# A change to a kernel

A Trainium2 kernel in Tile for eight cores. Each change is traced through the code before it is run; then its result is given, and at the end why.

## The inputs

From the reference program:

~~~python
D_MODEL = 1024
BATCH = 1
SEQ = 512
DEPTH = 2
CHUNK = 64
N_HEADS_M = 4
DH_M = 256
W_M = N_HEADS_M * DH_M
CONV_W = 4
N_HEADS_A = 8
DH_A = 128
W_A = N_HEADS_A * DH_A
N_HEADS_IDX = 8
DH_IDX = 64
IDX_W_SCALE = (N_HEADS_IDX ** -0.5) * (DH_IDX ** -0.5)
TOPK_MAX = 256
Q_BLOCK = 128
D_FF = 2816
ROPE_THETA = 10000.0
EPS = 1e-6
NEG = -1e30
FORGET_BIAS_LO = 3.0
FORGET_BIAS_HI = 6.0
SPLITS = (W_M, W_M, W_M, W_M, N_HEADS_M, N_HEADS_M, W_A, DH_A, DH_A,
          N_HEADS_IDX * DH_IDX, N_HEADS_IDX, DH_IDX, D_MODEL, D_MODEL)
N_IN = sum(SPLITS)
OFF_F = 4 * W_M + N_HEADS_M
kernel_name = 'hybrid_mlstm_dsa_sandwich_block'
_drawn_inputs = setup_float32
def setup_float32(seed: int = 0) -> dict:
    key = jax.random.key(0)
    ks = jax.random.split(key, 16)
    def nrm(k, shape, scale):
        return jax.random.normal(k, shape, jnp.float32) * scale
    def gain(k, shape):
        return 1.0 + 0.05 * jax.random.normal(k, shape, jnp.float32)
    b_in = nrm(ks[6], (DEPTH, N_IN), 0.02)
    b_in = b_in.at[:, OFF_F:OFF_F + N_HEADS_M].add(
        jnp.linspace(FORGET_BIAS_LO, FORGET_BIAS_HI, N_HEADS_M, dtype=jnp.float32))
    return {
        'x': nrm(ks[0], (BATCH, SEQ, D_MODEL), 1.0),
        'norm_mix_pre': gain(ks[1], (DEPTH, D_MODEL)),
        'norm_mix_post': gain(ks[2], (DEPTH, D_MODEL)),
        'norm_ffn_pre': gain(ks[3], (DEPTH, D_MODEL)),
        'norm_ffn_post': gain(ks[4], (DEPTH, D_MODEL)),
        'w_in': nrm(ks[5], (DEPTH, D_MODEL, N_IN), D_MODEL ** -0.5),
        'b_in': b_in,
        'conv_qk': nrm(ks[7], (DEPTH, CONV_W, 2 * W_M), CONV_W ** -0.5),
        'norm_mlstm_head': gain(ks[8], (DEPTH, W_M)),
        'norm_idx_k': gain(ks[9], (DEPTH, DH_IDX)),
        'w_branch_mlstm': nrm(ks[10], (DEPTH, W_M, D_MODEL), W_M ** -0.5),
        'w_branch_attn': nrm(ks[11], (DEPTH, W_A, D_MODEL), W_A ** -0.5),
        'w_out': nrm(ks[12], (DEPTH, D_MODEL, D_MODEL), D_MODEL ** -0.5),
        'w_ffn_gate': nrm(ks[13], (DEPTH, D_MODEL, D_FF), D_MODEL ** -0.5),
        'w_ffn_up': nrm(ks[14], (DEPTH, D_MODEL, D_FF), D_MODEL ** -0.5),
        'w_ffn_down': nrm(ks[15], (DEPTH, D_FF, D_MODEL), D_FF ** -0.5),
    }
def setup_float32(seed=0):
    import zlib
    import numpy as np
    out = dict(_drawn_inputs(seed))
    spreads = {}
    factors = {}
    for name, (base, spread) in spreads.items():
        noise = np.random.default_rng([zlib.crc32(name.encode()), seed]).standard_normal(out[name].shape)
        drawn = base * np.exp(spread * noise) if base else spread * noise
        out[name] = __import__('jax').numpy.asarray(drawn.astype(out[name].dtype))
    for name, factor in factors.items():
        out[name] = (out[name] * factor).astype(out[name].dtype)
    return out
def setup_inputs():
    return {k: jnp.asarray(v).astype(jnp.bfloat16) for k, v in setup_float32(0).items()}
~~~

## The kernel

This version passes the check below. Parts that the changes do not touch are left out, as marked.

~~~python
import contextlib
import math
import numpy as np
import ml_dtypes
import concourse.bass as bass
from concourse import mybir
from concourse.replica_groups import get_cc_xor_peer_info
BF = mybir.dt.bfloat16
F32 = mybir.dt.float32
ALU = mybir.AluOpType
ACTF = mybir.ActivationFunctionType
AX = mybir.AxisListType
G8 = [list(range(8))]
S = 512
DEPTH = 2
EPS = 1e-6
NEG = -1e30
OFF_MQ, OFF_MK, OFF_MV, OFF_MO = 0, 1024, 2048, 3072
OFF_IF = 4096
OFF_AQ = 4104
OFF_AK = 5128
OFF_GM = 5968
KVW = 840
IDX_W_SCALE = (8 ** -0.5) * (64 ** -0.5)
C8 = ("core_a", "core_b", "hbm")
CH = [q * 2 + j for j in range(2) for q in range(4)]
def input_shard_spec():
    return {
        "x": (None, C8, None),
        "w_ffn_gate": (None, None, C8),
        "w_ffn_up": (None, None, C8),
        "w_ffn_down": (None, C8, None),
    }
def _rope_table(dim):
    half = dim // 2
    inv = 10000.0 ** (-np.arange(half, dtype=np.float32) / np.float32(half))
    ang = np.arange(S, dtype=np.float32)[:, None] * inv[None, :].astype(np.float32)
    c, s = np.cos(ang).astype(np.float32), np.sin(ang).astype(np.float32)
    return np.concatenate([c, c], 1), np.concatenate([-s, s], 1)
def kernel(tc, ins, outs):
    nc = tc.nc
# ... lines 42 to 46 left out
    eye = np.eye(128, dtype=np.float32)
    f32_np = np.concatenate([
        eye,
        (p[:, None] % 64 == np.arange(64)[None, :]).astype(np.float32),
        np.where(p[:, None] > p[None, :], 1e30, 0.0).astype(np.float32),
        np.roll(eye, 64, axis=0),
    ], 1).astype(np.float32)
    sels = [
        ((p[:, None] // 64 == kh) & (p[:, None] % 64 == hf * 32 + p[None, :] % 32)).astype(np.float32)
        for hf in range(2) for kh in range(2)
    ]
    bf_np = np.concatenate([
        eye, np.full((128, 128), 1.0 / 1024), np.ones((128, 128)), np.full((128, 128), 1.0 / 256),
# ... lines 60 to 62 left out
    NB = bf_np.shape[1]
# ... lines 64 to 82 left out
    ):
        def psum(name, shape=(128, 512)):
            return pp.tile(list(shape), F32, name=name, tag="acc")
        def psum_t(shape, dt, name):
            return pt.tile(shape, dt, name=name, tag="tr")
        def f32w(name, shape=(128, 512)):
            return tp.tile(list(shape), F32, name=name, tag="f32w", bufs=4)
        tiles_of, dgs_of = {}, {}
        def small(name, shape, dt=F32, bufs=2):
            tiles_of[name] = t_ = tp.tile(list(shape), dt, name=name, tag=name, bufs=bufs)
            return t_
        def act_set(name):
            tc.keep_in_program_order(nc.scalar.preload_act_table_set(name))
        def warm(n, w=384):
            for _ in range(n):
                tc.keep_in_program_order(nc.tensor.matmul(idle[:, 0:w], lhsT=EYE, rhs=bc[:, 0:w], start=True, stop=True))
        EXP_SET = "exp_and_others"
        class InOrder:
            def __init__(self):
                self.last = None
            def __getattr__(self, name):
                def issue(*a, **k):
                    with contextlib.ExitStack() as st:
                        if self.last is not None:
                            st.enter_context(tc.issue_after(self.last))
                        r = getattr(nc.gpsimd, name)(*a, **k)
                    self.last = r.ins
                    return r
                return issue
        pool = InOrder()
        MANUAL = {mybir.EngineType.PE, mybir.EngineType.Activation, mybir.EngineType.DVE}
        LN_SET, SILU_SET = "natural_log_exp_and_others", "silu_and_others"
        def exchange(dst, src, pattern, gather, stream):
            with tc.collective(replica_groups=G8, shared_outs=[dst], sems=1, stream=stream) as cc:
                (recv,) = cc.sems
                kw = dict(repeat=pattern) if gather else dict(rearrange=pattern)
                cc.remote_dma_broadcast_einops(dst, src, remote_sem=recv, **kw)
                cc.wait_inc(recv, 16, acquire=[dst])
        def pair_exchange(dst, src, stream):
            with tc.collective(replica_groups=G8, shared_outs=[dst], sems=1, stream=stream) as cc:
                (recv,) = cc.sems
                for arm in tc.SwitchCoreId([mybir.EngineType.Pool], n=128):
                    peer = get_cc_xor_peer_info(arm.logical, 1, node_id_4=arm.node_id_4)
                    cc.remote_dma(dst, src, remote_sem=recv, pid=peer.peer_pid, routing_id=peer.peer_routing_id, dma_engine_mask=peer.peer_dma_mask)
                cc.wait_inc(recv, 16, acquire=[dst])
        def load(dst, src):
            tc.keep_in_program_order(nc.sync.dma_start(out=dst, in_=src))
        def load_cols(dst, src, step):
            for k in range(0, dst.shape[1], step):
                load(dst[:, k:k + step, :], src[:, k:k + step, :])
        x_in = tp.tile([64, 1024], BF, name="x_in", tag="f32w", bufs=4)
        load(x_in[:], ins["x"][0])
        bc = cp.tile([128, NB], BF, name="bc")
        blk = lambda i: bc[:, i * 128:(i + 1) * 128]
        EYE, ONES1024, ONES, ONES256, HEYE = (blk(i) for i in range(5))
        SEL = [[blk(5), blk(6)], [blk(7), blk(8)]]
        ROLL = blk(9)
        CAT, SAT = bc[:, 1280:1792], bc[:, 1792:2304]
        nc.scalar.dma_start(out=bc[:, 0:384], in_=bf_d[:, 0:384])
        idle = pw.tile([128, 512], F32, name="idle", tag="idle")
        grow = cp.tile([64, 128], BF, name="grow")
        rope = cp.tile([128, 384], F32, name="rope")
        CI, SI, CA, SA = rope[:, 0:64], rope[:, 64:128], rope[:, 128:256], rope[:, 256:384]
        nik_all = cp.tile([64, DEPTH, 64], BF, name="nik_all")
        gpid = nc.gpsimd.partition_id()
        for h in range(2):
            pool.dma_start(out=rope[h * 64:(h + 1) * 64, 0:128], in_=rope_d[bass.ds(gpid * 64, 64), 0:128])
        pool.dma_start(out=nik_all[:], in_=ins["norm_idx_k"][:, :].unsqueeze(0).broadcast_to([64, DEPTH, 64]))
        brow = cp.tile([1, DEPTH, KVW + 8], BF, name="brow")
        nc.scalar.dma_start(out=grow[0:16, :], in_=ins["norm_mix_pre"][:, :].rearrange("l (c p) -> (l c) p", p=128))
        fc = cp.tile([128, 448], F32, name="fc")
        EYEF, SELQ, TRIM, SWAP = fc[:, 0:128], fc[:, 128:192], fc[:, 192:320], fc[:, 320:448]
        NORMS = ("norm_mix_pre", "norm_mix_post", "norm_ffn_pre", "norm_ffn_post")
        def indexer_weights(l):
            wl = ins["w_in"][l].rearrange("(k p) c -> p k c", p=128)
            w_kv = wp.tile([128, 8, KVW + 8], BF, name="w_kv")
            load_cols(w_kv[:, :, 256:KVW], wl[:, :, OFF_AK + 256:OFF_AK + KVW], 1)
            load(w_kv[:, :, KVW:KVW + 8], wl[:, :, OFF_IF:OFF_IF + 8])
            return w_kv
        w_kv0 = indexer_weights(0)
        load(brow[:, :, 0:KVW], ins["b_in"][:, OFF_AK:OFF_AK + KVW].unsqueeze(0))
        load(brow[:, :, KVW:KVW + 8], ins["b_in"][:, OFF_IF:OFF_IF + 8].unsqueeze(0))
        ones_row = bc[0:1, 256:384]
        sel = cp.tile([4, 129], F32, name="sel")
        adm = cp.tile([128, 256], F32, name="adm")
        selb = cp.tile([4, 128], BF, name="selb")
        kcs = cp.tile([64, DEPTH, 128], F32, name="kcs")
        NP = 30
        prow = cp.tile([32, 128], BF, name="prow")
        pcol = cp.tile([128, NP], F32, name="pcol")
        gcol = cp.tile([128, 64], F32, name="gcol")
        PR = {}
        epsc = cp.tile([128, 1], F32, name="epsc")
        nc.vector.memset(epsc[:], EPS)
        l16 = cp.tile([128, 1], F32, name="l16")
        nc.vector.memset(l16[:], math.log(16.0))
        leps = cp.tile([128, 1], F32, name="leps")
        nc.vector.memset(leps[:], math.log(EPS / 2))
        ones4 = cp.tile([4, 1], F32, name="ones4")
        nc.vector.memset(ones4[:], 1.0)
        def key_tables(l_, eng):
            n_ = nik_all[:, l_, :]
            eng.tensor_tensor(out=kcs[:, l_, 0:64], in0=CI[0:64], in1=n_, op=ALU.mult)
            eng.tensor_tensor(out=kcs[:, l_, 64:96], in0=SI[0:64, 0:32], in1=n_[:, 32:64], op=ALU.mult)
            eng.tensor_tensor(out=kcs[:, l_, 96:128], in0=SI[0:64, 32:64], in1=n_[:, 0:32], op=ALU.mult)
        pid = nc.sync.partition_id()
        def more_constants():
            load(fc[:, 0:192], f32_d[:, 0:192])
            load(rope[0:64, 128:384], rope_d[bass.ds(pid * 64, 64), 128:384])
        def late_constants(part):
            if part == 0:
                load(sel[:], sel_d[bass.ds(pid, 1), :, :].rearrange("o a b -> (o a) b"))
                for h in range(2):
                    load(adm[h * 64:(h + 1) * 64, :], adm_d[bass.ds(pid, 1), h, :].broadcast_to([64, 256]))
                return
            if part == 1:
                load(bc[:, 1152:NB], bf_d[:, 1152:NB])
                return
            load(nmh[:], ins["norm_mlstm_head"][:, bass.ds(pid * 128, 128)].rearrange("l p -> p l"))
            load(bc[:, 384:1152], bf_d[:, 384:1152])
            load(fc[:, 192:448], f32_d[:, 192:448])
            for i in range(1, 4):
                load(grow[i * 16:(i + 1) * 16, :], ins[NORMS[i]][:, :].rearrange("l (c p) -> (l c) p", p=128))
        def param_rows():
            b_, c_ = ins["b_in"], ins["conv_qk"]
            col_ = bass.ds(pid * 128, 128)
            for l_ in range(DEPTH):
                for a_, nm in enumerate(("mq", "mk", "mv", "mo")):
                    PR[nm, l_, 0] = l_ * 4 + a_
                PR["aq", l_, 0] = 8 + l_
                for a_, nm in enumerate(("gm", "ga")):
                    PR[nm, l_, 0] = 10 + l_ * 2 + a_
                for j_ in range(4):
                    for a_, nm in enumerate(("cq", "ck")):
                        PR[nm, l_, j_] = 14 + l_ * 8 + j_ * 2 + a_
                load(prow[l_ * 4:l_ * 4 + 4, :], b_[l_, 0:4096].rearrange("(a c) -> a c", c=1024)[:, col_])
                load(prow[10 + l_ * 2:12 + l_ * 2, :], b_[l_, OFF_GM:OFF_GM + 2048].rearrange("(a c) -> a c", c=1024)[:, col_])
            load(prow[14:30, :], c_[:, :, :].rearrange("l j (a c) -> (l j a) c", c=1024)[:, col_])
            load(prow[8:10, :], b_[:, bass.ds(OFF_AQ + pid * 128, 128)])
        def param_cols():
            ppr = psum_t([128, NP], BF, "ppr")
            nc.tensor.transpose(ppr[:], prow[0:NP, :], EYE[0:NP, 0:NP])
            nc.scalar.copy(out=pcol[:], in_=ppr[:])
        nmh = cp.tile([128, DEPTH], BF, name="nmh")
        gcol0 = cp.tile([128, 16], F32, name="gcol0")
        def gain_cols(dst, n, copy=nc.vector.tensor_copy):
            pg_ = psum_t([128, n], BF, "pgc")
            nc.tensor.transpose(pg_[:], grow[0:n, :], EYE[0:n, 0:n])
            copy(out=dst[:].rearrange("p (n j q) -> p n j q", j=2, q=4), in_=pg_[:].rearrange("p (n q j) -> p n j q", j=2, q=4))
        def gain(i, l):
            r = i * 16 + l * 8
            src = gcol0 if i == 0 else gcol
            return src[:, r:r + 8].unsqueeze(2).broadcast_to([128, 8, 32])
        def col(*key):
            return pcol[:, PR[key]:PR[key] + 1]
        xT = [ap.tile([128, 8, 32], F32, name=f"xT{hf}") for hf in range(2)]
        px = psum_t([128, 8, 64], BF, "px")
        for kk in range(8):
            nc.tensor.transpose(px[:, kk, :], x_in[:, CH[kk] * 128:(CH[kk] + 1) * 128], EYE[0:64, 0:64])
        for hf in range(2):
            nc.vector.tensor_copy(out=xT[hf][:], in_=px[:, :, hf * 32:(hf + 1) * 32])
        gain_cols(gcol0, 16)
        warm(5, 256)
        def inv_rms(src, hf):
            sq = small(f"sq{hf}", [128, 8, 32], BF, 1)
            nc.scalar.activation(out=sq[:], in_=src, func=ACTF.Square)
            pr = psum_t([128, 32], F32, "pr")
            for kk in range(8):
                nc.tensor.matmul(pr[:], lhsT=ONES1024, rhs=sq[:, kk, :], start=kk == 0, stop=kk == 7)
            ln = small(f"ln{hf}", [128, 32], F32, 1)
            nc.scalar.activation(out=ln[:], in_=pr[:], func=ACTF.Ln, bias=epsc[:])
            rs = small(f"rs{hf}", [128, 32], F32, 1)
            nc.scalar.activation(out=rs[:], in_=ln[:], func=ACTF.Exp, scale=-0.5)
            return rs[:].unsqueeze(1).broadcast_to([128, 8, 32])
        def norm_chain(zT_fn, hf, g_post, g_pre, dst, keep=False):
            if zT_fn is not None:
                zT = zT_fn()
                yield
                zg = small(f"zg{hf}", [128, 8, 32], F32, 1)
                nc.vector.tensor_tensor(out=zg[:], in0=zT, in1=g_post, op=ALU.mult)
                rs = inv_rms(zT, hf)
                nc.vector.tensor_tensor(out=zg[:], in0=zg[:], in1=rs, op=ALU.mult)
                nc.vector.tensor_tensor(out=xT[hf][:], in0=xT[hf][:], in1=zg[:], op=ALU.add)
                yield
            if g_pre is None:
                return
            xg = small(f"xg{hf}", [128, 8, 32], F32, 1)
            (nc.vector if zT_fn is None else nc.gpsimd).tensor_tensor(out=xg[:], in0=xT[hf][:], in1=g_pre, op=ALU.mult)
            rs = inv_rms(xT[hf][:], hf)
            nc.vector.tensor_tensor(out=dst, in0=xg[:], in1=rs, op=ALU.mult)
            if keep:
                nc.vector.tensor_tensor(out=xg[:], in0=xg[:], in1=rs, op=ALU.mult)
        def interleave(gens, order):
            for i_ in order:
                next(gens[i_], None)
            for g_ in gens:
                for _ in g_:
                    pass
        def rope_apply(dst, src, Ct, St, n, d, P0, P1, name, eng=nc.vector):
            h = d // 2
            a = tp.tile([128, n, d], F32, name=f"ra{name}", tag=f"ra{n}_{d}")
            b = tp.tile([128, n, d], F32, name=f"rb{name}", tag=f"rb{n}_{d}")
            P = P1 - P0
            cb = Ct[P0:P1].unsqueeze(1).broadcast_to([P, n, d])
            eng.tensor_tensor(out=a[P0:P1], in0=src, in1=cb, op=ALU.mult)
            s1 = St[P0:P1, 0:h].unsqueeze(1).broadcast_to([P, n, h])
            s2 = St[P0:P1, h:d].unsqueeze(1).broadcast_to([P, n, h])
            eng.tensor_tensor(out=b[P0:P1, :, 0:h], in0=src[:, :, h:d], in1=s1, op=ALU.mult)
            eng.tensor_tensor(out=b[P0:P1, :, h:d], in0=src[:, :, 0:h], in1=s2, op=ALU.mult)
            eng.tensor_tensor(out=dst, in0=a[P0:P1], in1=b[P0:P1], op=ALU.add)
        hT = ap.tile([128, 8, 64], BF, name="hT")
        hTlo = ap.tile([128, 8, 64], BF, name="hTlo")
        def layer_pre(l, hf, h_all, zT_fn=None, g_post=None):
            hp_ = ap.tile([128, 8, 32], BF, name=f"hp{hf}")
            ts = slice(hf * 32, (hf + 1) * 32)
            yield from norm_chain(zT_fn, hf, g_post, gain(0, l), hp_[:], l == 0)
            exchange(h_all[:, hf], hp_[:], "R p k t -> S p R k t", True, f"h{hf}")
            (nc.scalar.copy if l == 0 else nc.vector.tensor_copy)(out=hT[:, :, ts], in_=hp_[:])
            if l == 0:
                nc.vector.tensor_tensor(out=hTlo[:, :, ts], in0=tiles_of[f"xg{hf}"][:], in1=hp_[:], op=ALU.subtract)
        def gathered(name):
            return ap.tile([128, 2, 8, 8, 32], BF, name=name, tag="h_all")
        act_set(LN_SET)
        h_all = gathered("h_all0")
        interleave([layer_pre(0, hf, h_all) for hf in range(2)], [0, 1])
        for l in range(DEPTH):
            hp = l == 0
            wl = ins["w_in"][l].rearrange("(k p) c -> p k c", p=128)
            w_kv = w_kv0 if l == 0 else indexer_weights(l)
            if l == 0:
                more_constants()
# ... lines 314 to 316 left out
            w_m = wp.tile([128, 8, 512], BF, name="w_m", tag="w_m")
            def load_m(i, o):
                load_cols(w_m[:, :, i * 128:(i + 1) * 128], wl[:, :, bass.ds(o + pid * 128, 128)], 2)
# ... lines 320 to 322 left out
            w_ag = wp.tile([128, 8, 384], BF, name="w_ag", tag="w_ag")
            w_aq, w_g = w_ag[:, :, 0:128], w_ag[:, :, 128:384]
            w_bm, w_ba, w_o = (wp.tile([128, 8, 1024], BF, name=n_) for n_ in ("w_bm", "w_ba", "w_o"))
            def load_square(w_, src):
                for k in range(8):
                    for c in range(2):
                        load(w_[:, k, c * 512:(c + 1) * 512], src[l, k * 128:(k + 1) * 128, c * 512:(c + 1) * 512])
            def load_rest():
                load_cols(w_aq, wl[:, :, bass.ds(OFF_AQ + pid * 128, 128)], 2)
                load_m(1, OFF_MK)
                if l == 0:
                    late_constants(1)
                load_m(2, OFF_MV)
                if l == 0:
                    late_constants(2)
                load_m(3, OFF_MO)
                for i in range(2):
                    load_cols(w_g[:, :, i * 128:(i + 1) * 128], wl[:, :, bass.ds(OFF_GM + i * 1024 + pid * 128, 128)], 2)
            def load_squares():
                load_square(w_ba, ins["w_branch_attn"])
                load_square(w_bm, ins["w_branch_mlstm"])
                load_square(w_o, ins["w_out"])
            def load_ffn():
                w_f2 = wp.tile([128, 8, 704], BF, name="w_f2", tag="w_m")
                w_fg, w_fu = w_f2[:, :, 0:352], w_f2[:, :, 352:704]
                load_cols(w_fg, ins["w_ffn_gate"][l].rearrange("(k p) c -> p k c", p=128), 1)
                load_cols(w_fu, ins["w_ffn_up"][l].rearrange("(k p) c -> p k c", p=128), 1)
                w_fd = wp.tile([128, 3, 1024], BF, name="w_fd", tag="w_ag")
                for kt in range(3):
                    r = 128 if kt < 2 else 96
                    for c in range(2):
                        load(w_fd[:r, kt, c * 512:(c + 1) * 512], ins["w_ffn_down"][l, kt * 128:kt * 128 + r, c * 512:(c + 1) * 512])
                return w_fg, w_fu, w_fd
            if l > 0:
                load_squares()
                load_m(0, OFF_MQ)
                load_rest()
            def own_mm(dst, w, c0, c1, n, idx=False):
                srcs = [hT] + ([hTlo] if (hp and idx) else [])
                for si, src in enumerate(srcs):
                    for kk in range(8):
                        for g, c in enumerate((c0, c1)):
                            nc.tensor.matmul(dst[g * 64:(g + 1) * 64], lhsT=src[:, kk, :], rhs=w[:, CH[kk], c:c + n], start=si == 0 and kk == 0, stop=False)
                for g, c in enumerate((c0, c1)):
                    nc.tensor.matmul(dst[g * 64:(g + 1) * 64], lhsT=ones_row[:, 0:64], rhs=brow[0:1, l, c:c + n], start=False, stop=True)
            def proj(name, w, c0):
                ps_ = psum(name)
                for kk in range(8):
                    nc.tensor.matmul(ps_[:], lhsT=w[:, CH[kk], c0:c0 + 128], rhs=h_all[:, :, :, kk, :], start=kk == 0, stop=kk == 7)
                return ps_[:].rearrange("p (h r t) -> p h r t", h=2, t=32)
            def nat(t_):
                return t_.rearrange("p (r h t) -> p h r t", h=2, t=32)
            qkT = ap.tile([128, 2, 2, 512], BF, name="qkT", tag="qkT")
            pres = {}
            def conv_weights(l_):
                for i in range(2):
                    dg = small(f"dg{i}", [128, 4, 128], BF, 1)
                    for j in range(4):
                        pool.tensor_scalar_mul(out=dg[:, j, :], in0=EYE, scalar1=col(("cq", "ck")[i], l_, j))
                    dgs_of[l_, i] = dg
            def qk_evac(i, pq):
                pre = small("pre", [128, 516], BF)
                nc.gpsimd.memset(pre[:, 0:4], 0.0)
                nc.scalar.activation(out=nat(pre[:, 4:516]), in_=pq, func=ACTF.Identity, bias=col(("mq", "mk")[i], l, 0))
                pres[i] = pre
            def qk_conv(i):
                dg, pre = dgs_of[l, i], pres[i]
                pc = psum("pc")
                for j in range(4):
                    nc.tensor.matmul(pc[:], lhsT=dg[:, j, :], rhs=pre[:, 1 + j:513 + j], start=j == 0, stop=j == 3)
                nc.scalar.activation(out=qkT[:, 0, i, :], in_=pc[:], func=ACTF.Silu)
            manual = contextlib.ExitStack()
            manual.enter_context(tc.manual_schedule(engines=MANUAL))
            if l == 0:
                key_tables(0, pool)
            warm(8, 256) if l == 0 else warm(5)
            pki = psum("pki")
            own_mm(pki[:, 0:80], w_kv, 768, 768, 80, idx=True)
            piq = psum("piq")
            own_mm(piq[:, 0:256], w_kv, 256, 512, 256, idx=True)
            ik = pki[0:64, 8:72]
            fsb = small("fsb", [64, 8])
# ... lines 405 to 409 left out
            rsk = small("rsk", [64, 1])
            nc.scalar.activation(out=rsk[:], in_=mv2[:, 1:2], func=ACTF.Ln, bias=epsc[0:64])
            nc.scalar.activation(out=rsk[:], in_=rsk[:], func=ACTF.Exp, scale=-0.5)
            kia = small("kia", [64, 64], F32, 1)
            kib = small("kib", [64, 64], F32, 1)
# ... lines 415 to 419 left out
            ki4 = tp.tile([64, 4, 64], BF, name="ki4")
# ... lines 421 to 432 left out
            NK = 2 if hp else 1
# ... lines 434 to 436 left out
            kip = tp.tile([128, 2, 64], BF, name="kip")
            nc.scalar.copy(out=kip[:, 0:NK], in_=ptk[:, 0:NK])
            kv_all = ap.tile([128, 4, 8, 64], BF, name="kv_all", tag="kv_all")
# ... lines 440 to 445 left out
            if hp:
                qir = tp.tile([128, 4, 64], F32, name="qir", tag="qir")
                rope_apply(qir[:], piq[:, 0:256].rearrange("p (n d) -> p n d", n=4), CI, SI, 4, 64, 0, 128, "qi")
                qi2 = tp.tile([128, 4, 2, 64], BF, name="qi2")
                nc.vector.tensor_copy(out=qi2[:, :, 0, :], in_=qir[:])
                nc.vector.tensor_tensor(out=qi2[:, :, 1, :], in0=qir[:], in1=qi2[:, :, 0, :], op=ALU.subtract)
            else:
                qi2 = tp.tile([128, 2, 2, 64], BF, name="qi2")
# ... lines 454 to 457 left out
            wsel = tp.tile([128, 4, 64], F32, name="wsel")
# ... lines 459 to 465 left out
            if_all = ap.tile([4, 2, 8, 64], F32, name="if_all", tag="if_all")
            exchange(if_all[:], ifp[:], "R p j t -> S p j R t", True, "if")
            NQ = qi2.shape[1]
            qiT = tp.tile([128, 4, 128], BF, name="qiT")
# ... lines 470 to 484 left out
            def key_value():
                pkv = psum("pkv")
                own_mm(pkv[:, 0:128], w_kv, 0, 128, 128)
                kf = tp.tile([64, 128], F32, name="kf", tag="qir")
                nc.scalar.copy(out=kf[:], in_=pkv[0:64, 0:128])
                kv_tok = tp.tile([128, 128], BF, name="kv_tok")
                nc.scalar.copy(out=kv_tok[64:128, :], in_=pkv[64:128, 0:128])
                rope_apply(kv_tok[0:64, :].unsqueeze(1), kf[:].unsqueeze(1), CA, SA, 1, 128, 0, 64, "k", pool)
                return kv_tok
# ... lines 494 to 497 left out
            rowA = ap.tile([4, 2, 512], F32, name="rowA", tag="zp0")
            rowB = ap.tile([4, 512], F32, name="rowB", tag="rowB")
            rowC = ap.tile([4, 3, 512], BF, name="rowC")
# ... lines 501 to 509 left out
            def head_sum(j):
                for kh in range(2):
                    nc.tensor.matmul(psS[kh * 64:(kh + 1) * 64, 0:256], lhsT=wsel[:, j, :], rhs=rls[j][:, kh * 256:(kh + 1) * 256], start=j == 0, stop=j == 3)
# ... lines 513 to 527 left out
            sc = ap.tile([128, 256], F32, name="sc")
            nc.vector.tensor_tensor(out=sc[:], in0=psS[:, 0:256], in1=adm[:], op=ALU.add)
            wk = ap.tile([128, 256], F32, name="wk")
            top = ap.tile([128, 128], F32, name="top")
# ... lines 532 to 542 left out
            aqb = tp.tile([128, 512], BF, name="aqb", tag="aqb")
# ... lines 544 to 548 left out
            aq1 = tp.tile([128, 512], BF, name="aq1", tag="aq1")
            pool.tensor_tensor(out=aq1[:], in0=aqb[:], in1=CAT, op=ALU.mult)
            aq2 = tp.tile([128, 512], BF, name="aq2")
            nc.scalar.copy(out=aq2[:], in_=prl[:])
            pool.tensor_tensor(out=aq2[:], in0=aq2[:], in1=SAT, op=ALU.mult)
            qa = ap.tile([128, 8, 64], BF, name="qa")
            pool.tensor_tensor(out=qa[:].rearrange("p s t -> p (s t)"), in0=aq1[:], in1=aq2[:], op=ALU.add)
            q_all = ap.tile([128, 8, 64], BF, name="q_all")
# ... lines 557 to 560 left out
            kvp = tp.tile([128, 2, 64], BF, name="kvp")
# ... lines 562 to 568 left out
            Mb = ap.tile([128, 512], F32, name="Mb", tag="Mb")
# ... lines 570 to 579 left out
            Md = ap.tile([128, 4, 128], F32, name="Md", tag="Md")
            pool.tensor_tensor(out=Md[:], in0=Mb[:].rearrange("p (t e) -> p t e", t=4), in1=TRIM.unsqueeze(1).broadcast_to([128, 4, 128]), op=ALU.add)
            pvf = proj("pvf", w_m, 256)
            vf = tp.tile([128, 512], BF, name="vf", tag="vf")
# ... lines 584 to 587 left out
            vt = ap.tile([128, 4, 128], BF, name="vt")
            nc.scalar.copy(out=vt[:], in_=pvt[:])
            sTs, dws = {}, {}
            def ml_decay(st):
                W = 512 - st * 128
                dw = f32w("dw")
                nc.scalar.activation(out=dw[:, 0:128], in_=Md[:, st, :], func=ACTF.Exp, scale=-1.0, bias=acol[:, st:st + 1])
                if W > 128:
                    nc.scalar.activation(out=dw[:, 128:W], in_=Mb[:, st * 128 + 128:512], func=ACTF.Exp, scale=-1.0, bias=acol[:, st:st + 1])
                dws[st] = dw
            def ml_score(st):
                W = 512 - st * 128
                pS = psum("pS")
                for d in range(2):
                    nc.tensor.matmul(pS[:, 0:W], lhsT=qkT[:, d, 1, st * 128:(st + 1) * 128], rhs=qkT[:, d, 0, st * 128:512], start=d == 0, stop=d == 1)
                sb = small("sb", [128, 512], BF)
                nc.scalar.copy(out=sb[:, 0:W], in_=pS[:, 0:W])
                sT = small("sT", [128, 512], BF)
                pool.tensor_tensor(out=sT[:, 0:W], in0=sb[:, 0:W], in1=dws[st][:, 0:W], op=ALU.mult)
                sTs[st] = sT
            acc = {}
            def ml_sum(st):
                W = 512 - st * 128
                if st == 0:
                    acc["n"], acc["d"] = psum("pn"), psum("pd")
                sT = sTs[st]
                nc.tensor.matmul(acc["n"][:, st * 128:512], lhsT=vt[:, st, :], rhs=sT[:, 0:W], start=st == 0, stop=st == 3)
                nc.tensor.matmul(acc["d"][:, st * 128:512], lhsT=ONES, rhs=sT[:, 0:W], start=st == 0, stop=st == 3)
# ... lines 616 to 622 left out
            vA = ap.tile([128, 4, 128], BF, name="vA")
            nc.scalar.copy(out=vA[:], in_=pva[:])
            qh = ap.tile([128, 2, 8, 32], BF, name="qh")
# ... lines 626 to 629 left out
            em2 = ap.tile([128, 512], F32, name="em2", tag="em")
# ... lines 631 to 635 left out
            mm2 = tp.tile([128, 128], F32, name="mm2")
# ... lines 637 to 639 left out
            mb = ap.tile([128, 256], BF, name="mb")
            nc.vector.tensor_scalar(out=mb[:], in0=sc[:], scalar1=thr[:], scalar2=NEG, op0=ALU.is_lt, op1=ALU.mult)
            PT = [ap.tile([128, 4, 2, 128], BF, name=f"PT{hf}") for hf in range(2)]
            haT = [ap.tile([128, 8, 32], BF, name=f"haT{hf}") for hf in range(2)]
            pls, pes = {}, {}
            def attn_logits(hf, hg):
                pl = psum("pl")
                for kh in range(2):
                    c = slice(kh * 256, (kh + 1) * 256)
                    nc.tensor.matmul(pl[:, c], lhsT=qh[:, hf, 4 * hg:4 * hg + 4, :], rhs=kT[:, c], start=True, stop=False)
                    nc.tensor.matmul(pl[:, c], lhsT=SEL[hf][kh], rhs=mb[:], start=False, stop=True)
                pls[hf, hg] = pl
            def attn_exp(hf, hg):
                pl = pls[hf, hg]
                nb = small("nb", [128, 1])
                nc.vector.tensor_reduce(out=nb[:], in_=pl[:], axis=AX.X, op=ALU.max, negate=True)
                pe = small("pe", [128, 512], BF)
                sm = small("sm", [128, 1])
                nc.scalar.activation(out=pe[:], in_=pl[:], func=ACTF.Exp, bias=nb[:], accum_out=sm[:])
                pes[hf, hg] = (pe, sm)
            def attn_scale(hf, hg):
                pe, sm = pes[hf, hg]
                ri = small("ri", [128, 1])
                nc.vector.reciprocal(out=ri[:], in_=sm[:])
                nc.vector.tensor_scalar_mul(out=pe[:], in0=pe[:], scalar1=ri[:])
            def attn_transpose(hf, hg):
                t_ = psum_t([128, 4, 128], BF, "PTp")
                for s_ in range(4):
                    nc.tensor.transpose(t_[:, s_, :], pes[hf, hg][0][:, s_ * 128:(s_ + 1) * 128], EYE)
                nc.vector.tensor_copy(out=PT[hf][:, :, hg, :], in_=t_[:])
            def attn_pv(hf):
                pho = psum("pho")
                for st in range(4):
                    nc.tensor.matmul(pho[:, 0:256], lhsT=vA[:, st, :], rhs=PT[hf][:, st, :, :], start=st == 0, stop=st == 3)
                nc.scalar.copy(out=haT[hf][:].rearrange("p k t -> p (k t)"), in_=pho[:, 0:256])
            gps = {}
            def gate_mm(i, w_, c0, k0, k1):
                if k0 == 0:
                    gps[i] = psum("pg")
                for kk in range(k0, k1):
                    nc.tensor.matmul(gps[i][:], lhsT=w_[:, CH[kk], c0:c0 + 128], rhs=h_all[:, :, :, kk, :], start=kk == 0, stop=kk == 7)
            def gate_src(i):
                return gps[i][:].rearrange("p (h r t) -> p h r t", h=2, t=32)
            gp = ap.tile([128, 8, 2, 64], BF, name="gp")
            def gate_act(i):
                gth = f32w("gth")
                nc.scalar.activation(out=nat(gth[:]), in_=gate_src(i), func=ACTF.Tanh, scale=0.5, bias=bo2[:, 2 + i:3 + i])
                pool.tensor_scalar(out=gp[:, :, i, :], in0=gth[:].rearrange("p (s t) -> p s t", s=8), scalar1=0.5, scalar2=0.5, op0=ALU.mult, op1=ALU.add)
# ... lines 688 to 696 left out
            og = ap.tile([128, 512], F32, name="og")
# ... lines 698 to 714 left out
            un = tp.tile([128, 512], BF, name="un", tag="vf")
            nc.scalar.copy(out=un[:], in_=pn[:])
            up = ap.tile([128, 8, 64], BF, name="up")
# ... lines 718 to 720 left out
            sqn = tp.tile([128, 512], BF, name="sqn", tag="aq1")
# ... lines 722 to 725 left out
            d2 = tp.tile([128, 512], BF, name="d2", tag="aqb")
            nc.vector.tensor_tensor(out=d2[:], in0=p2[:], in1=em2[:], op=ALU.max)
            attn_transpose(1, 1)
            pq2 = psum("pq2")
            nc.tensor.matmul(pq2[:], lhsT=ONES256, rhs=sqn[:], start=True, stop=False)
            nc.tensor.matmul(pq2[:], lhsT=EYE, rhs=d2[:], start=False, stop=True)
            ssp = ap.tile([128, 8, 64], F32, name="ssp", tag="em")
            nc.scalar.copy(out=ssp[:].rearrange("p r t -> p (r t)"), in_=pq2[:])
            ss_all = ap.tile([128, 8, 64], F32, name="ss_all")
            u_all = ap.tile([128, 8, 64], BF, name="u_all")
            with tc.collective(replica_groups=G8, shared_outs=[ss_all[:], u_all[:]], sems=1, stream="u") as cc:
                (recv,) = cc.sems
                cc.remote_dma_broadcast_einops(u_all[:], up[:], remote_sem=recv, rearrange="R p S t -> S p R t")
                cc.remote_dma_broadcast_einops(ss_all[:], ssp[:], remote_sem=recv, rearrange="R p S t -> S p R t")
                cc.wait_inc(recv, 32, acquire=[ss_all[:], u_all[:]])
            attn_pv(1)
            gate_mm(0, w_g, 0, 3, 8)
            gate_act(0)
            gate_mm(1, w_g, 128, 0, 8)
            gate_act(1)
            g_all = ap.tile([128, 8, 2, 64], BF, name="g_all")
            exchange(g_all[:], gp[:], "R p S g t -> S p R g t", False, "g")
            act_set(LN_SET)
            if l == 0:
                gain_cols(gcol, 64, nc.scalar.copy)
            def quarter_mm(name, w_, src):
                pb = psum(name)
                for k in range(8):
                    lhs, row = src(k)
                    for q in range(4):
                        nc.tensor.matmul(pb[q * 32:(q + 1) * 32, 0:256], lhsT=lhs, rhs=w_[:, row, q * 256:(q + 1) * 256], start=k == 0, stop=k == 7, tile_position=(0, q * 32))
                return pb
            def to_features(pb, name):
                br = small("br", [128, 256], BF)
                nc.scalar.copy(out=br[:], in_=pb[:, 0:256])
                tb = psum_t([128, 2, 128], BF, name)
                for j in range(2):
                    nc.tensor.transpose(tb[:, j, :], br[:, j * 128:(j + 1) * 128], EYE)
                return tb[:].rearrange("p j (q t) -> p (j q) t", q=4)
            gv = g_all[:].rearrange("p (q j) g t -> p g j q t", j=2)
            yT = [ap.tile([128, 8, 32], BF, name=f"yT{hf}") for hf in range(2)]
            pbs = {}
            def branch_mm(hf, bi):
                ts = slice(hf * 32, (hf + 1) * 32)
                if bi == 0:
                    pbs[hf, bi] = quarter_mm("pb", w_bm, lambda k: (um[:, k // 2, k % 2, ts], k))
                else:
                    pbs[hf, bi] = quarter_mm("pb", w_ba, lambda k: (haT[hf][:, k, :], k))
            def branch_gate(hf, bi, first):
                ts = slice(hf * 32, (hf + 1) * 32)
                tv = to_features(pbs[hf, bi], "tb").rearrange("p (j q) t -> p j q t", j=2)
                yv = yT[hf][:].rearrange("p (j q) t -> p j q t", j=2)
                if first:
                    nc.vector.tensor_tensor(out=yv, in0=tv, in1=gv[:, bi, :, :, ts], op=ALU.mult)
                else:
                    y2 = small("y2", [128, 2, 4, 32], BF)
                    nc.vector.tensor_tensor(out=y2[:], in0=tv, in1=gv[:, bi, :, :, ts], op=ALU.mult)
                    nc.vector.tensor_tensor(out=yv, in0=yv, in1=y2[:], op=ALU.add)
            f_all = gathered("f_all")
            def mixer_out(hf):
                def zT():
                    pz = quarter_mm("pz", w_o, lambda k: (yT[hf][:, k, :], CH[k]))
                    return to_features(pz, "tz")
                fp = ap.tile([128, 8, 32], BF, name=f"fp{hf}")
                yield from norm_chain(zT, hf, gain(1, l), gain(2, l), fp[:])
                exchange(f_all[:, hf], fp[:], "R p k t -> S p R k t", True, f"f{hf}")
            branch_mm(0, 1)
            branch_mm(1, 1)
            sv = ss_all[:].rearrange("p (h e) t -> p h e t", e=2)
            tot = tp.tile([128, 4, 64], F32, name="tot")
            nc.vector.tensor_tensor(out=tot[:], in0=sv[:, :, 0, :], in1=sv[:, :, 1, :], op=ALU.add)
            nc.scalar.activation(out=tot[:], in_=tot[:], func=ACTF.Ln)
            rsm = tp.tile([128, 4, 64], F32, name="rsm")
            nc.scalar.activation(out=rsm[:], in_=tot[:], func=ACTF.Exp, scale=-0.5)
            um = ap.tile([128, 4, 2, 64], BF, name="um")
            nc.vector.tensor_tensor(out=um[:], in0=u_all[:].rearrange("p (h e) t -> p h e t", e=2), in1=rsm[:].unsqueeze(2).broadcast_to([128, 4, 2, 64]), op=ALU.mult)
            branch_mm(0, 0)
            branch_gate(0, 1, True)
            branch_mm(1, 0)
            branch_gate(0, 0, False)
            branch_gate(1, 1, True)
            branch_gate(1, 0, False)
            manual.close()
            w_fg, w_fu, w_fd = load_ffn()
            interleave([mixer_out(0), mixer_out(1)], [0, 0, 1, 0, 1, 1])
            act_set(SILU_SET)
            warm(6)
            gT = [ap.tile([128, 3, 256], BF, name=f"gT{hf}", tag=("Mb", "Md")[hf]) for hf in range(2)]
            def ffn_up(hf):
                for ft in range(3):
                    r = 128 if ft < 2 else 96
                    pgf = psum("pgf")
                    puf = psum("puf")
                    for (pd_, w_) in ((pgf, w_fg), (puf, w_fu)):
                        for kk in range(8):
                            nc.tensor.matmul(pd_[:r, 0:256], lhsT=w_[:, CH[kk], ft * 128:ft * 128 + r], rhs=f_all[:, hf, :, kk, :], start=kk == 0, stop=kk == 7)
                    sg = f32w("sg", (128, 256))
                    nc.scalar.activation(out=sg[:r], in_=pgf[:r, 0:256], func=ACTF.Silu)
                    nc.vector.tensor_tensor(out=gT[hf][:r, ft, :], in0=sg[:r], in1=puf[:r, 0:256], op=ALU.mult)
            z_alls = [ap.tile([128, 8, 8, 32], BF, name=f"z_all{hf}", tag=("qkT" if hf == 0 else "kv_all")) for hf in range(2)]
            def ffn_down(hf):
                zp = ap.tile([128, 8, 8, 32], BF, name=f"zp{hf}", tag=f"zp{hf}")
                for kp in range(4):
                    pdn = psum("pdn")
                    for i in range(2):
                        kk = 2 * kp + i
                        for kt in range(3):
                            r = 128 if kt < 2 else 96
                            nc.tensor.matmul(pdn[:, i * 256:(i + 1) * 256], lhsT=w_fd[:r, kt, CH[kk] * 128:(CH[kk] + 1) * 128], rhs=gT[hf][:r, kt, :], start=kt == 0, stop=kt == 2)
                    dst = zp[:].rearrange("p s k t -> p k s t")[:, 2 * kp:2 * kp + 2]
                    src = pdn[:].rearrange("p (k s t) -> p k s t", k=2, t=32)
                    if kp % 2:
                        nc.vector.tensor_copy(out=dst, in_=src)
                    else:
                        nc.scalar.copy(out=dst, in_=src)
                exchange(z_alls[hf][:], zp[:], "R p S k t -> S p R k t", False, f"z{hf}")
            def ffn_zT(hf):
                warm(2 + hf)
                pz2 = psum("pz2")
                for r in range(8):
                    nc.tensor.matmul(pz2[:, 0:256], lhsT=HEYE, rhs=z_alls[hf][:, r, :, :], start=r == 0, stop=r == 7)
                return pz2[:, 0:256].rearrange("p (k t) -> p k t", t=32)
            if l + 1 < DEPTH:
                conv_weights(l + 1)
            ffn_up(0)
            ffn_up(1)
            act_set(LN_SET)
            ffn_down(0)
            ffn_down(1)
            if l + 1 < DEPTH:
                h_all = gathered("h_all1")
                interleave([layer_pre(l + 1, hf, h_all, lambda hf=hf: ffn_zT(hf), gain(3, l)) for hf in range(2)], [0, 0, 1, 0, 1, 1])
            else:
                ov = out[0].rearrange("(r h t) (q f) -> h q t r f", r=8, h=2, q=4)
                for hf in range(2):
                    for _ in norm_chain(lambda: ffn_zT(hf), hf, gain(3, l), None, None):
                        pass
                    xb = small(f"xb{hf}", [128, 8, 32], BF, 1)
                    nc.vector.tensor_copy(out=xb[:], in_=xT[hf][:])
                    po_ = psum_t([128, 2, 128], BF, "pxo")
                    for j in range(2):
                        nc.tensor.transpose(po_[:, j, :], xb[:, j * 4:(j + 1) * 4, :], EYE)
                    xo = small(f"xo{hf}", [128, 256], BF, 1)
                    nc.vector.tensor_copy(out=xo[:], in_=po_[:].rearrange("p j f -> p (j f)"))
                    x_all = ap.tile([128, 8, 256], BF, name=f"x_all{hf}", tag=f"zp{hf}")
                    exchange(x_all[:], xo[:], "R p f -> S p R f", True, f"x{hf}")
                    for q in range(4):
                        eng = nc.sync if q % 2 == 0 else nc.scalar
                        eng.dma_start(out=ov[hf, q], in_=x_all[q * 32:(q + 1) * 32, :, :])
~~~

## The check

Each version is built for the chip and then run in the instruction-level simulator with its race detector on. The run must end, and the outputs must be finite and agree with the reference within bounds. A version can fail by a data race, a semaphore race, a deadlock, NaN or inf, wrong values, a read of memory that it has not written, or a refusal by the build. The simulator fills memory that was never written with NaN and refuses most reads of bytes that still belong to an earlier tile. Tile gives a tile its slot at its first write; tiles of one tag take their slots in the order in which the code first writes them, while other ready work may be reordered; a deadlock over slots is found when the kernel is built. The race detector takes semaphore waits and drains, with what follows from them, as order. Queue order serves between TensorE's matmuls and transposes, except in the row-tile case below; on another engine it does not order a compute instruction's write after an earlier compute instruction's read, whatever the distance. It also counts as data races, when nothing orders them, two engines on one PSUM bank and 32-partition quadrant, reads included; two matmuls from different row tiles of one tiling mode into one bank and quadrant; and two Pool instructions in which different Q7 cores both read or both write the same 16 partitions, the cores being counted from each operand's start partition. A wait on an engine's compute instruction covers its earlier compute instructions. Most reads of SBUF or PSUM bytes last written under another tensor's name are refused, padding included.

## Change 1, to the kernel above

~~~diff
--- before.py
+++ after.py
@@ -50,6 +50,7 @@
         (p[:, None] % 64 == np.arange(64)[None, :]).astype(np.float32),
         np.where(p[:, None] > p[None, :], 1e30, 0.0).astype(np.float32),
         np.roll(eye, 64, axis=0),
+        (p[:, None] % 32 == p[None, :] % 32) / 1024,
     ], 1).astype(np.float32)
     sels = [
         ((p[:, None] // 64 == kh) & (p[:, None] % 64 == hf * 32 + p[None, :] % 32)).astype(np.float32)
@@ -111,7 +112,7 @@
                 return issue
         pool = InOrder()
         MANUAL = {mybir.EngineType.PE, mybir.EngineType.Activation, mybir.EngineType.DVE}
-        LN_SET, SILU_SET = "natural_log_exp_and_others", "silu_and_others"
+        LN_SET, RSQ_SET, SILU_SET = "natural_log_exp_and_others", "abs_reciprocal_sqrt_and_small", "silu_and_others"
         def exchange(dst, src, pattern, gather, stream):
             with tc.collective(replica_groups=G8, shared_outs=[dst], sems=1, stream=stream) as cc:
                 (recv,) = cc.sems
@@ -150,7 +151,9 @@
         pool.dma_start(out=nik_all[:], in_=ins["norm_idx_k"][:, :].unsqueeze(0).broadcast_to([64, DEPTH, 64]))
         brow = cp.tile([1, DEPTH, KVW + 8], BF, name="brow")
         nc.scalar.dma_start(out=grow[0:16, :], in_=ins["norm_mix_pre"][:, :].rearrange("l (c p) -> (l c) p", p=128))
-        fc = cp.tile([128, 448], F32, name="fc")
+        fc = cp.tile([128, 576], F32, name="fc")
+        gpost = cp.tile([128, DEPTH, 256], BF, name="gpost")
+        TOKQ = fc[:, 448:576]
         EYEF, SELQ, TRIM, SWAP = fc[:, 0:128], fc[:, 128:192], fc[:, 192:320], fc[:, 320:448]
         NORMS = ("norm_mix_pre", "norm_mix_post", "norm_ffn_pre", "norm_ffn_post")
         def indexer_weights(l):
@@ -200,8 +203,10 @@
                 return
             load(nmh[:], ins["norm_mlstm_head"][:, bass.ds(pid * 128, 128)].rearrange("l p -> p l"))
             load(bc[:, 384:1152], bf_d[:, 384:1152])
-            load(fc[:, 192:448], f32_d[:, 192:448])
-            for i in range(1, 4):
+            load(fc[:, 192:576], f32_d[:, 192:576])
+            for q in range(4):
+                load(gpost[q * 32:(q + 1) * 32], ins["norm_mix_post"][:, q * 256:(q + 1) * 256].unsqueeze(0).broadcast_to([32, DEPTH, 256]))
+            for i in range(2, 4):
                 load(grow[i * 16:(i + 1) * 16, :], ins[NORMS[i]][:, :].rearrange("l (c p) -> (l c) p", p=128))
         def param_rows():
             b_, c_ = ins["b_in"], ins["conv_qk"]
@@ -249,12 +254,10 @@
             pr = psum_t([128, 32], F32, "pr")
             for kk in range(8):
                 nc.tensor.matmul(pr[:], lhsT=ONES1024, rhs=sq[:, kk, :], start=kk == 0, stop=kk == 7)
-            ln = small(f"ln{hf}", [128, 32], F32, 1)
-            nc.scalar.activation(out=ln[:], in_=pr[:], func=ACTF.Ln, bias=epsc[:])
             rs = small(f"rs{hf}", [128, 32], F32, 1)
-            nc.scalar.activation(out=rs[:], in_=ln[:], func=ACTF.Exp, scale=-0.5)
+            nc.scalar.activation(out=rs[:], in_=pr[:], func=ACTF.Abs_reciprocal_sqrt, bias=epsc[:])
             return rs[:].unsqueeze(1).broadcast_to([128, 8, 32])
-        def norm_chain(zT_fn, hf, g_post, g_pre, dst, keep=False):
+        def norm_chain(zT_fn, hf, g_post, g_pre, dst, keep=False, eng=None):
             if zT_fn is not None:
                 zT = zT_fn()
                 yield
@@ -267,7 +270,7 @@
             if g_pre is None:
                 return
             xg = small(f"xg{hf}", [128, 8, 32], F32, 1)
-            (nc.vector if zT_fn is None else nc.gpsimd).tensor_tensor(out=xg[:], in0=xT[hf][:], in1=g_pre, op=ALU.mult)
+            (eng or (nc.vector if zT_fn is None else nc.gpsimd)).tensor_tensor(out=xg[:], in0=xT[hf][:], in1=g_pre, op=ALU.mult)
             rs = inv_rms(xT[hf][:], hf)
             nc.vector.tensor_tensor(out=dst, in0=xg[:], in1=rs, op=ALU.mult)
             if keep:
@@ -302,7 +305,7 @@
                 nc.vector.tensor_tensor(out=hTlo[:, :, ts], in0=tiles_of[f"xg{hf}"][:], in1=hp_[:], op=ALU.subtract)
         def gathered(name):
             return ap.tile([128, 2, 8, 8, 32], BF, name=name, tag="h_all")
-        act_set(LN_SET)
+        act_set(RSQ_SET)
         h_all = gathered("h_all0")
         interleave([layer_pre(0, hf, h_all) for hf in range(2)], [0, 1])
         for l in range(DEPTH):
@@ -391,6 +394,7 @@
                 for j in range(4):
                     nc.tensor.matmul(pc[:], lhsT=dg[:, j, :], rhs=pre[:, 1 + j:513 + j], start=j == 0, stop=j == 3)
                 nc.scalar.activation(out=qkT[:, 0, i, :], in_=pc[:], func=ACTF.Silu)
+            act_set(LN_SET)
             manual = contextlib.ExitStack()
             manual.enter_context(tc.manual_schedule(engines=MANUAL))
             if l == 0:
@@ -745,7 +749,7 @@
             gate_act(1)
             g_all = ap.tile([128, 8, 2, 64], BF, name="g_all")
             exchange(g_all[:], gp[:], "R p S g t -> S p R g t", False, "g")
-            act_set(LN_SET)
+            act_set(RSQ_SET)
             if l == 0:
                 gain_cols(gcol, 64, nc.scalar.copy)
             def quarter_mm(name, w_, src):
@@ -768,7 +772,7 @@
             def branch_mm(hf, bi):
                 ts = slice(hf * 32, (hf + 1) * 32)
                 if bi == 0:
-                    pbs[hf, bi] = quarter_mm("pb", w_bm, lambda k: (um[:, k // 2, k % 2, ts], k))
+                    pbs[hf, bi] = quarter_mm("pb", w_bm, lambda k: (um[hf][:, k // 2, k % 2, :], k))
                 else:
                     pbs[hf, bi] = quarter_mm("pb", w_ba, lambda k: (haT[hf][:, k, :], k))
             def branch_gate(hf, bi, first):
@@ -783,22 +787,34 @@
                     nc.vector.tensor_tensor(out=yv, in0=yv, in1=y2[:], op=ALU.add)
             f_all = gathered("f_all")
             def mixer_out(hf):
-                def zT():
-                    pz = quarter_mm("pz", w_o, lambda k: (yT[hf][:, k, :], CH[k]))
-                    return to_features(pz, "tz")
+                pz = quarter_mm("pz", w_o, lambda k: (yT[hf][:, k, :], CH[k]))
+                yield
+                br = small("br", [128, 256], BF)
+                ssq = small("ssq", [128, 1])
+                nc.scalar.activation(out=br[:], in_=pz[:, 0:256], func=ACTF.Square, accum_out=ssq[:])
+                ptq = psum_t([128, 1], F32, "ptq")
+                nc.tensor.matmul(ptq[:], lhsT=TOKQ, rhs=ssq[:], start=True, stop=True)
+                rst = small("rst", [128, 1])
+                nc.scalar.activation(out=rst[:], in_=ptq[:], func=ACTF.Abs_reciprocal_sqrt, bias=epsc[:])
+                nc.vector.scalar_tensor_tensor(out=br[:], in0=pz[:, 0:256], scalar=rst[:], in1=gpost[:, l, :], op0=ALU.mult, op1=ALU.mult)
+                tz = psum_t([128, 2, 128], BF, "tz")
+                for j in range(2):
+                    nc.tensor.transpose(tz[:, j, :], br[:, j * 128:(j + 1) * 128], EYE)
+                nc.vector.tensor_tensor(out=xT[hf][:], in0=xT[hf][:], in1=tz[:].rearrange("p j (q t) -> p (j q) t", q=4), op=ALU.add)
+                yield
                 fp = ap.tile([128, 8, 32], BF, name=f"fp{hf}")
-                yield from norm_chain(zT, hf, gain(1, l), gain(2, l), fp[:])
+                yield from norm_chain(None, hf, None, gain(2, l), fp[:], eng=nc.gpsimd)
                 exchange(f_all[:, hf], fp[:], "R p k t -> S p R k t", True, f"f{hf}")
             branch_mm(0, 1)
             branch_mm(1, 1)
             sv = ss_all[:].rearrange("p (h e) t -> p h e t", e=2)
             tot = tp.tile([128, 4, 64], F32, name="tot")
             nc.vector.tensor_tensor(out=tot[:], in0=sv[:, :, 0, :], in1=sv[:, :, 1, :], op=ALU.add)
-            nc.scalar.activation(out=tot[:], in_=tot[:], func=ACTF.Ln)
-            rsm = tp.tile([128, 4, 64], F32, name="rsm")
-            nc.scalar.activation(out=rsm[:], in_=tot[:], func=ACTF.Exp, scale=-0.5)
-            um = ap.tile([128, 4, 2, 64], BF, name="um")
-            nc.vector.tensor_tensor(out=um[:], in0=u_all[:].rearrange("p (h e) t -> p h e t", e=2), in1=rsm[:].unsqueeze(2).broadcast_to([128, 4, 2, 64]), op=ALU.mult)
+            nc.scalar.activation(out=tot[:], in_=tot[:], func=ACTF.Abs_reciprocal_sqrt)
+            um = [ap.tile([128, 4, 2, 32], BF, name=f"um{hf}") for hf in range(2)]
+            for hf in range(2):
+                ts = slice(hf * 32, (hf + 1) * 32)
+                nc.vector.tensor_tensor(out=um[hf][:], in0=u_all[:].rearrange("p (h e) t -> p h e t", e=2)[:, :, :, ts], in1=tot[:, :, ts].unsqueeze(2).broadcast_to([128, 4, 2, 32]), op=ALU.mult)
             branch_mm(0, 0)
             branch_gate(0, 1, True)
             branch_mm(1, 0)
@@ -807,7 +823,7 @@
             branch_gate(1, 0, False)
             manual.close()
             w_fg, w_fu, w_fd = load_ffn()
-            interleave([mixer_out(0), mixer_out(1)], [0, 0, 1, 0, 1, 1])
+            interleave([mixer_out(0), mixer_out(1)], [0, 1, 0, 1, 0, 1])
             act_set(SILU_SET)
             warm(6)
             gT = [ap.tile([128, 3, 256], BF, name=f"gT{hf}", tag=("Mb", "Md")[hf]) for hf in range(2)]
@@ -849,7 +865,7 @@
                 conv_weights(l + 1)
             ffn_up(0)
             ffn_up(1)
-            act_set(LN_SET)
+            act_set(RSQ_SET)
             ffn_down(0)
             ffn_down(1)
             if l + 1 < DEPTH:
@@ -860,12 +876,12 @@
                 for hf in range(2):
                     for _ in norm_chain(lambda: ffn_zT(hf), hf, gain(3, l), None, None):
                         pass
-                    xb = small(f"xb{hf}", [128, 8, 32], BF, 1)
+                    xb = tp.tile([128, 8, 32], BF, name=f"xb{hf}", tag=f"sq{hf}")
                     nc.vector.tensor_copy(out=xb[:], in_=xT[hf][:])
                     po_ = psum_t([128, 2, 128], BF, "pxo")
                     for j in range(2):
                         nc.tensor.transpose(po_[:, j, :], xb[:, j * 4:(j + 1) * 4, :], EYE)
-                    xo = small(f"xo{hf}", [128, 256], BF, 1)
+                    xo = small("br", [128, 256], BF)
                     nc.vector.tensor_copy(out=xo[:], in_=po_[:].rearrange("p j f -> p (j f)"))
                     x_all = ap.tile([128, 8, 256], BF, name=f"x_all{hf}", tag=f"zp{hf}")
                     exchange(x_all[:], xo[:], "R p f -> S p R f", True, f"x{hf}")
~~~

### Trace

1. The diff, in order.
- `f32_np` gains a 128-column block.
- `RSQ_SET` is added.
- `fc` widens from 448 to 576 columns. `gpost` [128, 2, 256] BF and view `TOKQ` are new.
- `late_constants(2)` loads `fc[:, 192:576]` and four `gpost` blocks. The `grow` loop becomes `range(2, 4)`.
- `inv_rms` drops `ln` and uses `Abs_reciprocal_sqrt`.
- `norm_chain` takes `eng`.
- Table preloads change, with a new `act_set(LN_SET)` before the manual block.
- `mixer_out` is rewritten with `br`, `ssq`, `ptq`, `rst`, `tz`.
- `um` is split into two tiles, and `rsm` goes.
- The interleave order is changed.
- `xb` moves to tag `sq{hf}`, and `xo` to tag `br`.

2. `TOKQ`. The four old blocks are 128+64+128+128 = 448 columns, so the new one is 448:576. It is written by `load(fc[:, 192:576], f32_d[:, 192:576])`. Does it give the mean? Entry (p, m) is 1/1024 where p%32 == m%32. For token 5 it sums rows 5, 37, 69, 101. Each row of `ssq` holds the sum over 256 features, so the total covers 1024 features. The scale is right. The declaration of `f32_d` is left out, so its width is not judged.

3. `gpost`. `quarter_mm` puts features q*256:(q+1)*256 of token t in partition q*32+t. The loads for q=0..3 fill partitions 0:32, 32:64, 64:96 and 96:128 from `q * 256:(q + 1) * 256`. For q=3 that is features 768:1024. All 128 partitions and both layers are written before the first use in `mixer_out`, and Tile tracks that write. This closes.

4. The `grow` rows. The tile is [64, 128] BF. Its printed writers are `grow[0:16, :]` on the scalar queue and, now, i=2 for rows 32:48 and i=3 for rows 48:64. Formerly i=1 wrote rows 16:32. Does a reader still name those rows? `gain_cols(gcol0, 16)` reads rows 0:16 only, which is safe. At layer 0, after `act_set(RSQ_SET)`, the unchanged call `gain_cols(gcol, 64, nc.scalar.copy)` runs `nc.tensor.transpose(pg_[:], grow[0:n, :], EYE[0:n, 0:n])` with n=64. That operand covers rows 0:64, so it includes 16:32. No printed line writes those sixteen rows: `grow` appears in no memset, and the new post-norm data goes to `gpost` instead. They keep the simulator's NaN fill.

5. Consequence of step 4. Is the hole harmless because `gain(1, l)` is gone? Columns 16:32 of `gcol` are indeed no longer used: `gain(2, l)` takes 32:48 and `gain(3, l)` takes 48:64. But the transpose reads the unwritten rows as its data operand, and `copy(out=dst..., in_=pg_...)` moves all 64 columns into `gcol`. The Trainium skill's page "TensorE: Matmul & The Clock Gate" describes a transpose as a MATMUL with transpose mode on and an identity as the other operand. Whether NaN stays within its own columns or spreads through the contraction does not alter that the read has no writer. The fault stands on every schedule and every core, because the branch is static at l == 0.

6. `inv_rms`. `pr` is a mean of squares, nonnegative, plus EPS from `epsc`. The reciprocal square root gives the same value as Ln then Exp at scale -0.5. `ln` has no remaining reader. The function itself is a new name. The Trainium skill does not list it, so membership in the named set is not decided here.

7. `mixer_out` operands. `pz` rows 0:128, columns 0:256, are all written by four column tiles. Square writes `br`, with fp32 `accum_out` into `ssq`. The matmul takes fp32 `TOKQ` and `ssq` into `ptq` [128, 1] in PSUM. `scalar_tensor_tensor` has one PSUM tensor input, `pz`, and one SBUF input, `gpost`. The page "PSUM — Partial Sum Buffer" allows at most one PSUM tensor input, so this is legal. The scalar `rst` is in SBUF at partition 0, like `gpost`. The Vector write of `br` follows the Scalar write of the same tile, and Tile orders that WAW.

8. Layout of `tz`. Transposing columns j*128:(j+1)*128 gives partition = feature within the chunk, and column q*32+t. Index (j q) = j*4+q holds feature chunk 2q+j, which equals `CH[j*4+q]`. This matches `xT`, whose chunk kk holds `CH[kk]`. For kk=0, 3, 7 the chunks are 0, 6, 7. The addition is aligned.

9. Generator order [0,1,0,1,0,1]. The first two steps issue `pz` for halves 0 and 1. The middle two do the scaling and addition. In the last two, `norm_chain(None, ...)` yields nothing and runs through to the exchange. Two `br`, two `ssq` and two `rst` slots fit two halves. The `xT[hf]` update precedes `xg` in program order and is tracked.

10. `um`. For hf=1 the slices are 32:64 of `u_all` and `tot`. Each [128, 4, 2, 32] tile is read by `um[hf][:, k // 2, k % 2, :]`; k=7 reads [3, 1]. The lambda runs inside `quarter_mm`, called after both multiplies. `tot` is rewritten in place on Scalar before the Vector reads. Removing `rsm` leaves no reader.

11. Retagged tiles. `xb` is 512 bytes per partition, the same as `sq{hf}`, whose last reader is the norm matmul before it. The two `xo` take the two `br` slots after `mixer_out` has finished with them. No cycle appears. The default `bufs` of `tp` is left out. Space falls on balance: `rsm`, both `ln`, both `xb` and both `xo` outweigh `gpost` and the 512 bytes of `fc`.

12. Weighing. Layout, scaling and operand rules hold. The unseen set name and pool default carry small uncertainty. The certain fault is the read of `grow[16:32, :]` by the 64-row transpose at layer 0. It is met before any use of `gcol`, and NaN further on would only follow from it. The forecast is a failure by a read of unwritten memory.

Verdict before the run: it reads memory that it has not written, or goes out of bounds (chance of passing: 6 in 100).

### Result

The version produced NaN or inf.

~~~text
concourse.bass_interp.WorkerFailure: Worker process crashed during simulation: 1 (exit code 1), 2 (exit code 1), 3 (exit code 1), 4 (exit code 1), 5 (exit code 1), 6 (exit code 1), 7 (exit code 1), 8 (exit code 1)
Worker 1 raised bass_rust.NonfiniteError: pgc_1102 has 2048 nan elements, 25%
(The other workers' errors are in this exception's `raised`, and on stderr.)
~~~

## Trying a fix

Step 4 found this fault. `pgc_1102` is the [128, 64] result of `gain_cols(gcol, 64, ...)`: 2048 of 8192 elements, 25%, are the sixteen columns from `grow[16:32, :]`. Restoring `range(1, 4)` fills them and keeps the single 64-row transpose.

~~~diff
--- before.py
+++ after.py
@@ -207,5 +207,5 @@
             for q in range(4):
                 load(gpost[q * 32:(q + 1) * 32], ins["norm_mix_post"][:, q * 256:(q + 1) * 256].unsqueeze(0).broadcast_to([32, DEPTH, 256]))
-            for i in range(2, 4):
+            for i in range(1, 4):
                 load(grow[i * 16:(i + 1) * 16, :], ins[NORMS[i]][:, :].rearrange("l (c p) -> (l c) p", p=128))
         def param_rows():
~~~

With i=1 restored, all 64 rows of `grow` are written before the transpose reads them, and the columns for `gain(2, l)` and `gain(3, l)` keep their places. No tile grows; one small load returns to the sync queue. The new `mixer_out` had not been shown to finish, so a fault in its squares, scaling or rounding could still appear. Its layout and scale recount correctly, so that risk is small. Chance of passing: 90 in 100.

The patched version passed the check.

The patched version passed, which confirms that the missing rows were the fault and that the new `mixer_out` and table set hold in this check; it was not run on a chip. The patch cures the read by giving the rows their writer. It gives up only the saved load, whose transposed columns nothing printed uses. A memset of `grow` before its loads, or a transpose limited to the rows still used, should also serve; neither was run.

## Why change 1 failed

The deciding rule comes from the check: memory never written holds NaN, and a version can fail by NaN or inf, here in `pgc_1102`, although no printed line uses the columns of `gcol` that it would fill. Before the change, the i=1 pass of the loop in `late_constants` protected the transpose by filling `grow[16:32, :]`, the rows then needed by `gain(1, l)`.

On a chip, not run, the rows would hold leftover bytes that land in `gcol` columns 16:32, which no printed line reads, so likely only the checker objects.

The trace in hindsight. The trace found the right fault, but the predicted failure kind was not the one reported: step 12 says "The forecast is a failure by a read of unwritten memory", while the simulator let the read through and reported NaN in its result. "It is met before any use of `gcol`" in the same step holds, since the error names the PSUM tile `pgc_1102`, not `gcol`. Step 4 decided the case by listing the writers of `grow`. The 25% settles step 5's open doubt: the NaN did not spread. The patched version keeps the new function and table set, and it passed, which does not by itself settle step 6's doubt about membership in the named set. Steps 2 and 11 rested partly on left-out lines, and step 6 left open whether the new function belongs to the named table set.

To carry over. When a change shortens a load loop because one consumer is gone, check every remaining whole-tile read of that buffer, here a 64-row transpose, for rows that now have no writer, even if their results are no longer used.
